# A change to a kernel

A Trainium2 kernel in raw Bass. Each change is traced through the code before it is run; then its result is given, and at the end why.

## The inputs

From the reference program:

~~~python
D_MODEL = 1024
BATCH = 1
SEQ = 512
DEPTH = 2
RET_HEADS = 4
RET_DK = 128
RET_DV = 256
RET_CHUNK = 128
SWA_Q_HEADS = 16
SWA_KV_HEADS = 2
SWA_HEAD_DIM = 64
WINDOW = 128
SWA_BLOCK = 128
D_FF = 2816
ROPE_THETA = 10000.0
NORM_EPS = 1e-6
MAX_POS_OFFSET = 1024
N_MOD = 9
RET_QK_WIDTH = RET_HEADS * RET_DK
RET_V_WIDTH = RET_HEADS * RET_DV
SWA_Q_WIDTH = SWA_Q_HEADS * SWA_HEAD_DIM
SWA_KV_WIDTH = SWA_KV_HEADS * SWA_HEAD_DIM
IN_SPLITS = (RET_QK_WIDTH, RET_QK_WIDTH, RET_V_WIDTH, RET_V_WIDTH, SWA_Q_WIDTH, SWA_KV_WIDTH, SWA_KV_WIDTH, D_MODEL, D_MODEL)
IN_COLS = sum(IN_SPLITS)
kernel_name = 'hybrid_retention_swa_macaron_adaln'
_drawn_inputs = setup_inputs
def setup_inputs(seed: int = 0) -> dict:
    key = jax.random.key(seed)
    ks = jax.random.split(key, 20)
    f32 = jnp.float32
    def dense(k, shape, fan_in, mult=1.0):
        return jax.random.normal(k, shape, f32) * (mult * fan_in ** -0.5)
    def gains(k, shape):
        return 1.0 + 0.05 * jax.random.normal(k, shape, f32)
    x = jax.random.normal(ks[0], (BATCH, SEQ, D_MODEL), f32)
    c = jax.random.normal(ks[1], (BATCH, D_MODEL), f32)
    offset = jax.random.randint(ks[2], (BATCH, 1), 0, MAX_POS_OFFSET, dtype=jnp.int32)
    positions = (offset + jnp.arange(SEQ, dtype=jnp.int32)[None, :]).astype(jnp.int32)
    return {
        'x': x,
        'c': c,
        'positions': positions,
        'norm_ffn1': gains(ks[3], (DEPTH, D_MODEL)),
        'norm_mix': gains(ks[4], (DEPTH, D_MODEL)),
        'norm_ffn2': gains(ks[5], (DEPTH, D_MODEL)),
        'final_norm': gains(ks[6], (D_MODEL,)),
        'w_ada': dense(ks[7], (DEPTH, D_MODEL, N_MOD * D_MODEL), D_MODEL, 0.5),
        'b_ada': 0.02 * jax.random.normal(ks[8], (DEPTH, N_MOD * D_MODEL), f32),
        'ffn1_w_up': dense(ks[9], (DEPTH, D_MODEL, 2 * D_FF), D_MODEL),
        'ffn1_w_down': dense(ks[10], (DEPTH, D_FF, D_MODEL), D_FF),
        'ffn2_w_up': dense(ks[11], (DEPTH, D_MODEL, 2 * D_FF), D_MODEL),
        'ffn2_w_down': dense(ks[12], (DEPTH, D_FF, D_MODEL), D_FF),
        'w_in': dense(ks[13], (DEPTH, D_MODEL, IN_COLS), D_MODEL),
        'sinks': jax.random.normal(ks[14], (DEPTH, SWA_Q_HEADS), f32),
        'w_branch_ret': dense(ks[15], (DEPTH, RET_V_WIDTH, D_MODEL), RET_V_WIDTH),
        'w_branch_swa': dense(ks[16], (DEPTH, SWA_Q_WIDTH, D_MODEL), SWA_Q_WIDTH),
        'w_out': dense(ks[17], (DEPTH, D_MODEL, D_MODEL), D_MODEL),
    }
def setup_inputs(seed=0):
    import zlib
    import numpy as np
    out = dict(_drawn_inputs(seed))
    spreads = {}
    factors = {'norm_ffn1': 5.276, 'norm_mix': 3.673, 'norm_ffn2': 5.129, 'sinks': 38.052}
    for name, (base, spread) in spreads.items():
        noise = np.random.default_rng([zlib.crc32(name.encode()), seed]).standard_normal(out[name].shape)
        drawn = base * np.exp(spread * noise) if base else spread * noise
        out[name] = jnp.asarray(drawn.astype(out[name].dtype))
    for name, factor in factors.items():
        out[name] = (out[name] * factor).astype(out[name].dtype)
    return out
~~~

## The kernel

This version passes the check below. Parts that the changes do not touch are left out, as marked.

~~~python
import numpy as np
import concourse.bass as bass
from concourse import mybir
from contextlib import ExitStack, contextmanager
D, T, DEPTH, P = 1024, 512, 2, 128
FF = 2816
KT = D // P
TT = T // P
FT = FF // P
HALF = FT // 2
RH, DV = 4, 256
QH, HD = 16, 64
EPS = 1e-6
MOD_TILES = 9 * KT
# ... lines 15 to 30 left out
JOBS, FIRST_JOBS, FIRST_PAIRS = 36, 8, 2
FIRST_BUFS, ROW_GROUPS = 4, 4
GROUPS, SCALE, SHIFT = KT // 2, 0, 1
# ... lines 34 to 58 left out
K_ID, K_COL = 0, P
K_FOLD = K_COL + 8
K_DECAY = K_FOLD + P
K_MASK = K_DECAY + RH * T
K_LATER, K_EARLIER, K_OWN, K_NONE = (K_MASK + P * n for n in range(4))
K_ALL = K_MASK + 4 * P
def constants():
# ... lines 66 to 76 left out
    for h in range(RH):
        log_gamma = np.log1p(-(2.0 ** (-5.0 - h)))
        k[:, K_DECAY + h * T:K_DECAY + (h + 1) * T] = np.where(rel >= 0, np.exp(np.maximum(rel, 0) * log_gamma), 0.0) * P ** -0.5
# ... lines 80 to 85 left out
def decoder(nc, x, c, positions, norm_ffn1, norm_mix, norm_ffn2, final_norm, w_ada, b_ada,
            ffn1_w_up, ffn1_w_down, ffn2_w_up, ffn2_w_down, w_in, sinks, w_branch_ret,
            w_branch_swa, w_out, consts, out):
# ... lines 89 to 91 left out
    with ctx:
        def sb(name, shape, dtype):
            return ctx.enter_context(nc.sbuf_tensor("sb_" + name, shape, dtype))
        def sem(name):
            return ctx.enter_context(nc.semaphore(name))
# ... lines 97 to 102 left out
        K = sb("consts", [P, K_DECAY + 3 * D], F)
# ... lines 104 to 106 left out
        vcols = sb("vector_cols", [P, 64 + 2 * MOD_TILES], F)
        c_act = sb("c_act", [P, KT], F)
        mod = sb("mod", [P, MOD_TILES], F)
        gain = sb("gain", [P, KT], F)
        half_gate = sb("half_gate", [P, KT], F)
        sink = sb("sinks", [P, DEPTH * QH], F)
# ... lines 113 to 131 left out
        vec_rows = view(6400, 384).rearrange("p (a c) -> p a c", c=P)
        xn = [view(T * k, T) for k in range(KT)]
        out_tok = view(0, 4096).rearrange("p (t d) -> p t d", d=D)
        first_raw = [view(at, 2 * D) for at in (4096, 8448, 10496)] + [K[:, K_DECAY:K_DECAY + 2 * D]]
# ... lines 136 to 149 left out
        probs_t = [[view(10496 + T * b, T).rearrange("p (a n i) -> p a n i", a=2, n=2) for b in range(2)],
                   [a.rearrange("p (a n i) -> p a n i", a=2, n=2) for a in (K[:, K_ALL:K_ALL + T], pos_f[:, :])]]
        silu_g = view(11520, 1024).rearrange("p (e t) -> p e t", e=2)
        V = XV[:, :, :].rearrange("p (h e) t -> p h (e t)", h=RH).rearrange("p h (t e) -> p h t e", e=DV)
        ident, ones = K[:, K_ID:K_ID + P], K[:, K_COL + 4:K_COL + 5]
        fold_rows = K[:, K_FOLD:K_FOLD + P]
# ... lines 156 to 162 left out
        pA = [ctx.enter_context(nc.psum_tensor(f"ps_proj{s}", [P, T], F)) for s in range(2)]
        pM = ctx.enter_context(nc.psum_tensor("ps_mid", [P, 4, T], F))
        pO = ctx.enter_context(nc.psum_tensor("ps_o", [P, T], F))
        pS = ctx.enter_context(nc.psum_tensor("ps_small", [P, T], F))
        last_banks = [pA[0], pA[1], pO, pS]
        pC, pU = pM[:, 3, :], pM[:, 2, :]
        turn_banks = [pA[0], pA[1], pM[:, 0, :], pM[:, 1, :]]
        row_banks, row_turns = [pM[:, 2 + n, 0:256] for n in range(2)], [pS[:, 256 * n:256 * (n + 1)] for n in range(2)]
        pair_banks = [pA, [pM[:, 0, :], pM[:, 1, :]]]
        first_banks = [[pA[0][:, :], pA[1][:, :]], [pM[:, 0, :], pM[:, 1, :]], [pM[:, 2, :], pM[:, 3, :]]]
        x_spill = nc.dram_tensor("x_spill", [P, KT * T], F, kind="Internal").ap()
        const_in, vec_in, tables_in = sem("const_in"), sem("vec_in"), sem("tables_in")
# ... lines 175 to 181 left out
        first_used, row_copied, row_turned, cols_made = (sem(n) for n in ("first_used", "row_copied", "row_turned", "cols_made"))
# ... lines 183 to 187 left out
        cols_ps, cols_done, c_done = sem("cols_ps"), sem("cols_done"), sem("c_done")
# ... lines 189 to 212 left out
        carrier = {"sp": sem("sp_carrier"), "pool": sem("pool_carrier"), "dve": sem("dve_carrier"), "pe": sem("pe_carrier")}
# ... lines 214 to 267 left out
        def in_next_layer(eng, l, f, work):
            if f == 0:
                work()
            else:
                if l < DEPTH - 1:
                    work()
        def in_last_layer(eng, l, work):
            if l > DEPTH - 2:
                work()
        block = ctx.enter_context(nc.Block())
        def angles(eng, st, col, n, ang, tmp):
            def op(out, in0, *a):
                st.mark(eng.tensor_scalar(out, in0, *a))
                st.wait()
            op(ang, pos_f[:, :], K[:, K_COL + col:K_COL + col + 1], None, ALU.mult)
            op(n, ang, 1.0 / TWO_PI, ROUND, ALU.mult, ALU.add)
            op(n, n, ROUND, None, ALU.subtract)
            for part in (C1, C2, C3):
                op(tmp, n, part, None, ALU.mult)
                st.mark(eng.tensor_tensor(ang, ang, tmp, ALU.subtract))
                st.wait()
# ... lines 289 to 296 stand in the diff
                    sp.sem_inc(carrier["sp"], 1)
                sp.dma_start(raw[s][:, 0:k * P].rearrange("p (k c) -> p k c", k=src.shape[1]), src).then_inc(landed[s], 16)
            def shift_load(l, name, p, srcs):
                for s in range(2):
                    sp.wait_ge(shift_made, shift_no(l, name) + 2 * p + s - 1)
                    sp.sem_inc(carrier["sp"], 1)
                    sp.dma_start(shift_raw[s].rearrange("p (k c) -> p k c", c=P), srcs[s]).then_inc(shift_in[s], 16)
            def next_shift_load(l, p):
                with sp.If(l < DEPTH - 1):
                    next_l = nc.s_assert_within(l + 1, 1, DEPTH - 1, skip_runtime_bounds_check_because="the last layer does not come here")
                    shift_load(next_l, "ffn1", p, [up_v[0][next_l, s, p] for s in range(2)])
            def ffn_loads(l, f, half):
                name, first = FFN[f]
                b0 = pair_no(l, first + half * HALF_PAIRS)
                def up(i, b, carried=False):
                    for s in range(2):
                        load(b, s, up_v[f][l, s, HALF * half + i], carried=carried)
# ... lines 314 to 318 left out
                elif f:
# ... lines 320 to 322 left out
                with sp.Fori(1 if half else 3, HALF) as i:
# ... lines 324 to 326 left out
                with sp.Fori(0, KT // 2) as j:
                    for s in range(2):
                        load(b0 + HALF + j, s, down_v[f][l, half, 2 * j + s], HALF)
            def tables():
                sp.dma_start(K[:, K_DECAY:K_ALL], consts[:, K_DECAY:]).then_inc(tables_in, 16)
                sp.dma_start(sink[:, :], sinks.rearrange("l h -> (l h)").unsqueeze(0).broadcast_to([P, DEPTH * QH])).then_inc(tables_in, 16)
            for t in range(TT):
                sp.dma_start(xtok[:, t, :], x[0, P * t:P * (t + 1), :]).then_inc(x_in[t], 16)
            ada_rows = w_ada[0].rearrange("(r p) n -> p r n", p=P)
            first_up_v = ffn1_w_up[0].rearrange("(k p) n -> p k n", p=P)
            for g in range(GROUPS):
                for kind, at in ((SCALE, D), (SHIFT, 0)):
                    n = 2 * g + kind
                    if n >= FIRST_BUFS:
                        sp.wait_ge(first_used, n - FIRST_BUFS + 1)
                    sp.dma_start(first_raw[n % FIRST_BUFS].rearrange("p (r c) -> p r c", r=KT),
                                 ada_rows[:, :, at + 256 * g:at + 256 * (g + 1)]).then_inc(first_in[n], 16)
                for s in range(2):
                    if g >= 2:
                        sp.wait_ge(first_w_lo, 2 * (g - 2) + s + 1)
                    sp.dma_start(first_w[s][g % 2].rearrange("p (k c) -> p k c", k=2),
# ... lines 348 to 350 left out
            sp.wait_ge(first_used, 2 * GROUPS)
            tables()
            with sp.Fori(0, DEPTH) as l:
                with sp.If(l > 0):
# ... lines 355 to 361 left out
                for j in range(2 * V_PAIRS):
                    if j == 4:
                        sp.wait_ge(sq_ready, 3 * KT * l + 2 * KT)
                        sp.dma_start(x_spill, XV[:, :, :].rearrange("p k t -> p (k t)")).then_inc(x_out, 16)
                    at = RV_COL + T * (j // 4)
                    load(pair_no(l, V0 + j // 2), j % 2, rv_v[l, j % 4][:, :, at:at + T], carried=j < 2)
                with sp.Fori(0, RH) as i:
# ... lines 369 to 375 left out
                with sp.Fori(0, KT) as m:
                    load(pair_no(l, GATE_S0) + m, 0, in_v[l, GS + m])
                    load(pair_no(l, GATE_S0) + m, 1, sq_v["swa"][l, m])
                sp.wait_ge(rb_ready, 4 * l + 3)
                sp.sem_inc(carrier["sp"], 1)
                for first, end in ((0, 4), (4, KT)):
                    p = first // 4
                    shift_load(l, "ffn2", p, [up_v[1][l, s, p] for s in range(2)])
                    with sp.Fori(first, end) as m:
                        load(pair_no(l, GATE_R0) + m, 0, in_v[l, GR + m])
                        load(pair_no(l, GATE_R0) + m, 1, sq_v["ret"][l, m])
                    if first == 0:
                        sp.wait_ge(split_lo, LAYER_SPLITS * l + NORM_SPLIT["ffn2"])
                        sp.wait_ge(x_out, 16 * (l + 1))
                        sp.dma_start(XV[:, :, :].rearrange("p k t -> p (k t)"), x_spill).then_inc(x_back, 16)
                with sp.Fori(0, KT // 2) as j:
# ... lines 392 to 395 left out
            for n in range(TT):
                for done, at in ((o_first, 0), (o_last, T)):
                    sp.wait_ge(done, n + 1)
                    sp.dma_start(out[0, P * n:P * (n + 1), at:at + T], out_tok[:, n, at:at + T]).then_inc(stored, 16)
            sp.wait_ge(stored, 16 * 2 * TT)
        @block.gpsimd
        def _(pool):
            st = Steps(pool, pool_step)
            pool.wait_ge(const_in, 16 * 2)
# ... lines 405 to 436 left out
            with st.loop(0, DEPTH, LAYER_SHIFTS * 2) as l:
# ... lines 438 to 470 left out
                    if i:
                        last = values_lo(i)
                    last.then_inc(head_in, 1)
                    if i:
                        sum_pairs(i - 1)
                sum_pairs(RH - 1)
                for p in range(2):
                    for s in range(2):
                        shift_products(l, "ffn2", p, s, mod_done, fold_no(l, MIX_FOLD) + 2)
                for k in range(1, ADDED + 1):
                    add_squares(3 * l + 2, k)
                with pool.If(l < DEPTH - 1):
                    for p in range(2):
                        for s in range(2):
                            shift_products(l + 1, "ffn1", p, s, mod_done, fold_no(l, NEXT_FOLD) + 2)
                for k in range(1, ADDED + 1):
                    add_squares(3 * l + 3, k)
# ... lines 488 to 493 stand in the diff
            for l in range(DEPTH):
                act.dma_start(vec_rows[0:MOD_TILES, 1 + l, :], b_ada[l].rearrange("(k p) -> k p", p=P)).then_inc(vec_in, 16)
            act.wait_ge(c_ps, 1)
            act.activation(c_act[:, :], pO[:, 0:KT], ACT.Silu).then_inc(c_done, 1)
            def split_weights(b, s, n):
                act.wait_ge(landed[s], 16 * (b + 1))
                act.wait_ge(unit_done, 2 * b + s + 1)
                act.activation(Whi[s][:, 0:n], raw[s][:, 0:n], ACT.Copy).then_inc(hi_ready, 1)
            def square(no, k, s, ready, value):
                act.wait_ge(ready, value)
                if not isinstance(no, int):
                    act.wait_ge(ss_ready, no)
                if not isinstance(k, int) or k >= 3:
                    act.wait_ge(sq_used, ADDED * no + k - 2)
                to = square_sum if isinstance(k, int) and k == 0 else squares[:, s, :]
                act.activation(to, XV[:, k, :], ACT.Square).then_inc(sq_ready, 1)
            def trig(cos, sin, col, done):
# ... lines 511 to 513 left out
                act.activation(cos[:, :], cos[:, :], ACT.Sin, scale=-1.0, bias=K[:, K_COL + 5:K_COL + 6])
                act.activation(sin[:, :], sin[:, :], ACT.Sin, scale=K[:, K_COL + col:K_COL + col + 1]).then_inc(tables_done, 1)
# ... lines 516 to 519 left out
            def load_next_layers_job(l, n):
                if l < DEPTH - 1:
# ... lines 522 to 529 left out
            def norm_hi(l, name, k, b):
# ... lines 531 to 534 left out
                elif k >= first:
# ... lines 536 to 538 left out
            def copy_row(l, name):
                act.wait_ge(rb_ready, 4 * l + NORM_NO[name] + 1)
                act.wait_ge(t_ready, LAYER_SPLITS * l + NORM_SPLIT[name] + 2)
                act.activation(rstd_row, pO[:, :], ACT.Copy).then_inc(row_ready, 1)
# ... lines 543 to 571 left out
            def ffn(l, f):
                name, first = FFN[f]
                for half in range(2):
# ... lines 575 to 577 left out
                    def up(i, n_next, load=None, split_first=True, bank=pA[0][:, :], split=True):
# ... lines 579 to 590 left out
                    if half == 0:
# ... lines 592 to 601 left out
                        up(2, UP_UNIT, job, False, bank=pA[0][:, :] if f or l else first_banks[2][0])
# ... lines 603 to 611 left out
                    def down(j, n_next, load=None):
                        end = half == 1 and isinstance(j, int) and j > 0
                        def last_square_halves(l, g):
                            act.activation(side[:, 0:1], ident[:, 0:1], ACT.Sqrt)
                            act.wait_ge(sq_used, ADDED * (3 * l + 3) + KT - 3)
                            for n, (ready, value, done) in enumerate(((half_added, 1, half_squared), (bank_free[1], g + 2, sq_ready))):
# ... lines 618 to 622 left out
                        for s in range(2):
# ... lines 624 to 627 left out
                            if end and f and l == DEPTH - 1 and s:
                                last_square_halves(l, g0 + HALF + j)
                            elif half == 1:
# ... lines 631 to 654 left out
            def copy_own(no, w, half, bank=0):
                blocks = pM[:, bank:bank + 2, :].rearrange("p a (n b j) -> p a n b j", n=2, b=2)
# ... lines 657 to 669 left out
            def swa_out(no, tile):
                act.wait_ge(o_ps, no + 1)
                act.activation(Ahi[:, KT + tile, :], pO[:, :], ACT.Copy).then_inc(o_hi, 1)
# ... lines 673 to 683 left out
            act.activation(sm[:, 124:125], ident[:, 0:1], ACT.Sqrt)
# ... lines 685 to 688 left out
            def copy_x(k):
                act.wait_ge(xt_ps, k + 1)
                act.activation(XV[:, k, :], turn_banks[k % 4][:, :], ACT.Copy).then_inc(xt_act, 1)
            def copy_first_row(n):
                act.wait_ge(first_used, n + 1)
                if n > 1:
                    act.wait_ge(row_turned, n - 1)
                act.activation(first_row[n % 2], row_banks[n % 2], ACT.Copy).then_inc(row_copied, 1)
            def first_weights(g):
                for s in range(2):
                    act.wait_ge(first_w_in[2 * g + s], 16)
                    act.activation(Ahi[:, FIRST_PAIRS + 2 * g + s, :], first_w[s][g % 2], ACT.Copy).then_inc(first_w_hi, 1)
            def first_hi(k):
                act.wait_ge(xn_shifted, k + 1)
                act.activation(normalised("ffn1", k)[0], xn[k], ACT.Copy).then_inc(split_hi, 1)
            act.wait_ge(first_v, 1)
            act.activation(rs_t[:, 0:TT], rs_v[:, 0:TT], ACT.Sqrt).then_inc(first_root, 1)
# ... lines 706 to 714 stand in the diff
                act.wait_ge(landed[s], 16 * (FIRST_PAIRS + 1))
                act.activation(Whi[s][:, 0:UP_UNIT], raw[s][:, 0:UP_UNIT], ACT.Copy).then_inc(hi_ready, 1)
            act.dma_start(pos_i[:, :], positions.broadcast_to([P, T])).then_inc(pos_in, 16)
            act.activation(sm[:, 124:125], ident[:, 0:1], ACT.Silu)
            for l in range(DEPTH):
                ffn(l, 0)
                b = pair_no(l, KV_PAIR)
                def hi(*ks):
                    for k in ks:
                        norm_hi(l, "mix", k, b)
                split_weights(b + 1, 0, UP_UNIT)
                hi(0)
                copy_row(l, "mix")
                hi(1, 2)
                split_weights(b + 1, 1, UP_UNIT)
                hi(3, 4, 5)
                split_weights(b + 2, 0, UP_UNIT)
# ... lines 732 to 744 left out
                for p in range(1, V_PAIRS):
                    if p % 2 == 1:
                        split_weights(pair_no(l, V0 + p + 1), 0, UP_UNIT)
                        for tt in range(TT):
# ... lines 749 to 753 left out
                            for h in range(2):
                                last = act.activation(V[:, 2 * (p // 2) + h, tt, :], pM[:, tt, DV * h:DV * (h + 1)],
                                                      ACT.Identity, bias=neg_mean[:, 2 * n + h:2 * n + h + 1])
                            last.then_inc(v_done, 1)
                    else:
                        act.wait_ge(sv_ps, l + 1)
                        act.activation(sv_all.rearrange("p v t d -> p t v d"), pS[:, :].rearrange("p (t v d) -> p t v d", v=2, d=HD), ACT.Copy).then_inc(sv_done, 1)
# ... lines 761 to 765 left out
                def start_query(i, s):
                    b, g = pair_no(l, HEAD0) + 3 * i, gated_no(l, HEAD0) + 3 * i
                    swap(b, s, g, LAYER_ROPES * l + 1 + 4 * i + s, pA[s], HD // 2)
                    split_weights(b + 1, s, UP_UNIT)
                def middle(i):
# ... lines 771 to 774 left out
                    swap(b + 1, 0, g + 1, rope0 + 2, pA[0], P // 2)
                    copy_own(h0 + 1, 1, 1)
                    split_weights(b + 2, 0, UP_UNIT)
                    swap(b + 1, 1, g + 1, rope0 + 3, pA[1], P // 2)
# ... lines 779 to 785 left out
                    def gate(s):
# ... lines 787 to 790 left out
                        act.activation(side, pA[s][:, :], ACT.Tanh, scale=0.5).then_inc(swapped, 1)
# ... lines 792 to 802 left out
                def tail(i, start):
# ... lines 804 to 808 left out
                    for e in range(2):
                        act.activation(probs[1][:, T * e:T * (e + 1)], pM[:, 2 + e, :], ACT.Square).then_inc(ysq, 1)
# ... lines 811 to 820 left out
                with act.Fori(0, KT // 2) as j:
                    for s in range(2):
# ... lines 823 to 826 left out
                        act.activation(side, pA[0][:, :], ACT.Tanh, scale=0.5).then_inc(bank_free[0], 1)
# ... lines 828 to 830 left out
                with act.Fori(0, KT) as m:
# ... lines 832 to 834 left out
                    act.activation(side, pA[0][:, :], ACT.Tanh, scale=0.5).then_inc(bank_free[0], 1)
# ... lines 836 to 852 left out
            act.wait_ge(rstd_ready, 4 * DEPTH + 1)
# ... lines 854 to 857 left out
        def _(dve):
# ... lines 859 to 905 left out
            def rstd_of(n, scale, ready, value, last_scale=None, sums=None):
                y, a, v = rstd[:, 0:n], rs_t[:, 0:n], rs_v[:, 0:n]
                dve.wait_ge(ready, value)
                chain = [
                    lambda: dve.tensor_scalar(v, pS[:, 0:n] if sums is None else sums, scale, EPS, ALU.mult, ALU.add),
# ... lines 911 to 929 left out
            def norm_rstd(no):
                dve.wait_ge(ss_ready, no + 1)
                dve.reduce_sum(ss_sums, pS[:, :].rearrange("p (t i) -> p t i", i=P), AX.X).then_inc(sums_done, 1)
# ... lines 933 to 941 left out
            def norm_tile(l, name, k):
                if k >= 3:
                    dve.wait_ge(split_lo, LAYER_SPLITS * l + NORM_SPLIT[name] + k - 2)
                dve.scalar_tensor_tensor(tbuf[k % 3], pO[:, :] if k < 2 else rstd_row, gain[:, k:k + 1], XV[:, k, :],
# ... lines 946 to 1007 left out
            def add_gated(s, g, b, m):
                dve.wait_ge(unit_done, 2 * b + s + 3)
                dve.scalar_tensor_tensor(XV[:, m, :], pA[s][:, :], half_gate[:, bass.ds(m, 1)], XV[:, m, :],
                                         ALU.mult, ALU.add).then_inc(bank_free[s], 1)
            def add_gated_halves(b, m):
                dve.wait_ge(unit_done, 2 * b + 4)
                for n, done in enumerate((half_added, bank_free[1])):
                    cols = slice(T // 2 * n, T // 2 * (n + 1))
                    dve.scalar_tensor_tensor(XV[:, m, cols], pA[1][:, cols], half_gate[:, m:m + 1], XV[:, m, cols],
# ... lines 1017 to 1023 left out
            def ffn(l, f):
                name, first = FFN[f]
                for half in range(2):
# ... lines 1027 to 1029 left out
                    def up(i, n_next, jobs=None, split_first=True, bank=pA[1][:, :], split=True):
# ... lines 1031 to 1046 left out
                    def next_layers_job(n):
                        if l < DEPTH - 1:
                            ada_sum_job(l, JOBS + n, n)
                    if half == 0:
# ... lines 1051 to 1063 left out
                        up(2, UP_UNIT, job, False, pA[1][:, :] if f or l else first_banks[2][1])
# ... lines 1065 to 1067 left out
                        if f == 0:
                            ada_store(fold_no(l, GATE_FOLD), FIRST_JOBS, GATE_JOBS, MOD_TILES * l + 2 * FIRST_JOBS)
                        else:
                            if l < DEPTH - 1:
                                ada_store(fold_no(l, NEXT_FOLD), 0, FIRST_JOBS, MOD_TILES * (l + 1))
                        halve_gate(l, name)
                    else:
                        own = None if f else own_job
                        def early_job(n):
                            if l < DEPTH - 1:
# ... lines 1078 to 1083 left out
                    def down(j, n_next, between=lambda: None):
                        first, end = half == 1 and isinstance(j, int) and j == 0, half == 1 and isinstance(j, int) and j == KT // 2 - 1
                        no = 3 * l + (3 if f else 1)
                        for s in range(2):
                            if end and f and l == DEPTH - 1 and s:
# ... lines 1089 to 1095 left out
                            if first and s == 0:
                                if f == 0:
                                    ada_store(fold_no(l, MIX_FOLD), mixed, MIX_JOBS, MOD_TILES * l + 2 * mixed)
                                    dve.wait_ge(mod_done, fold_no(l, MIX_FOLD) + 2)
                                    gain_of(l, "mix", no)
                                else:
                                    if l < DEPTH - 1:
# ... lines 1103 to 1129 left out
            def rope(no, side_no, ps, cos, sin, outs, s=None):
# ... lines 1131 to 1139 left out
                for to, p0, p1 in outs:
                    last = dve.tensor_tensor(to, work[p0:p1], side[p0:p1], ALU.add)
                last.then_inc(rope_done, 1)
            def maxima(no, l, i, t, half, w):
                dve.wait_ge(own_copied, no + 1)
                bank = SCORE_BANK[(t, half)]
                blocks = pM[:, bank:bank + 2, :].rearrange("p a (n b j) -> p a n b j", n=2, b=2)
                later = K[:, K_LATER:K_LATER + P].bitcast(I32)
# ... lines 1148 to 1151 left out
                else:
                    none = K[:, K_NONE:K_NONE + P].unsqueeze(1).broadcast_to([P, 2, P])
# ... lines 1154 to 1173 left out
            def probs_out(no, half):
                turned = pS[:, :].rearrange("p (a n i) -> p a n i", a=2, n=2)
                to = probs_t[half]
                own, earlier = K[:, K_OWN:K_OWN + P], K[:, K_EARLIER:K_EARLIER + P]
# ... lines 1178 to 1184 left out
            def swa_out(no, tile):
                dve.wait_ge(o_hi, no + 1)
                dve.tensor_tensor(Alo[:, KT + tile, :], pO[:, :], Ahi[:, KT + tile, :].bitcast(F), ALU.subtract).then_inc(o_done, 1)
# ... lines 1188 to 1190 left out
            def first_columns(g, kind):
                n, at, cols = 2 * g + kind, 2 * g + (KT if kind == SCALE else 0), sm[:, 126:128]
# ... lines 1193 to 1196 left out
                if kind == SCALE:
# ... lines 1198 to 1203 left out
            def scaled_x(k):
                st.mark(dve.tensor_tensor(xn[k], XV[:, k, :], pO[:, :], ALU.mult))
            def shifted_x(k):
                dve.tensor_scalar(xn[k], xn[k], gain[:, k:k + 1], mod[:, k:k + 1], ALU.mult, ALU.add).then_inc(xn_shifted, 1)
            def first_weights(g, s):
                dve.wait_ge(first_w_hi, 2 * g + s + 1)
                at = FIRST_PAIRS + 2 * g + s
                dve.tensor_tensor(Alo[:, at, :], first_w[s][g % 2], Ahi[:, at, :].bitcast(F), ALU.subtract).then_inc(first_w_lo, 1)
# ... lines 1212 to 1216 left out
            dve.wait_ge(cols_ps, 1)
            dve.tensor_copy(vcols[:, :], pS[:, 0:64 + 2 * MOD_TILES]).then_inc(cols_done, 1)
# ... lines 1219 to 1221 left out
            copy_x(2)
            dve.wait_ge(first_root, 1)
            st.mark(dve.reciprocal(y, a))
            st.wait()
            st.mark(dve.tensor_tensor(a, y, y, ALU.mult))
            st.wait()
            st.mark(dve.scalar_tensor_tensor(a, a, -0.5, v, ALU.mult, ALU.mult))
            st.wait()
            dve.scalar_tensor_tensor(y, a, 1.5, y, ALU.add, ALU.mult).then_inc(rstd_ready, 1)
            copy_x(4)
            copy_x(6)
            dve.wait_ge(xt_dve, KT // 2)
            dve.wait_ge(xt_act, KT // 2)
            dve.wait_ge(rb_ready, 1)
            scaled_x(0)
            dve.wait_ge(cols_done, 1)
            first_columns(0, SCALE)
# ... lines 1239 to 1252 stand in the diff
                    scaled_x(2 * g + 3)
            for s in range(2):
                split_weights(FIRST_PAIRS, s, UP_UNIT)
            dve.sem_inc(gain_ready, 1)
            dve.sem_inc(t_ready, KT)
            for l in range(DEPTH):
                ffn(l, 0)
                if l == 0:
                    dve.wait_ge(tables_in, 32)
                    st.mark(dve.tensor_scalar(sink[:, :], sink[:, :], -1.0, None, ALU.mult))
                    st.wait()
                b, g = pair_no(l, KV_PAIR), gated_no(l, KV_PAIR)
                def tile(k):
                    norm_tile(l, "mix", k)
                def lo(k):
                    norm_lo(l, "mix", k)
                def scaled_unit(s, to):
                    dve.wait_ge(unit_done, 2 * b + s + 3)
                    dve.tensor_tensor(to, pA[s][:, :], rstd_row, ALU.mult).then_inc(bank_free[s], 1)
# ... lines 1272 to 1282 left out
                ada_store(fold_no(l, REST_FOLD), rest, JOBS - rest, MOD_TILES * l + 2 * rest)
# ... lines 1284 to 1306 left out
                for p in range(1, V_PAIRS):
# ... lines 1308 to 1312 left out
                    else:
                        for tt in range(TT):
# ... lines 1315 to 1322 left out
                            st.mark(dve.reduce_sum(m, pM[:, tt, :].rearrange("p (h e) -> p h e", h=2), AX.X))
# ... lines 1324 to 1328 left out
                def start_query(i, s):
                    b, side0, rope0, n0 = numbers(i)
                    rope(rope0 + s, side0 + s, pA[s], cos_s, sin_s, [(sq[:, s, :], 0, P)], s)
                def middle(i):
                    b, side0, rope0, n0 = numbers(i)
                    h0 = 4 * n0
                    def retention_rope(n, tile):
                        rope(rope0 + 2 + n, side0 + 2 + n, pA[n], cos_r, sin_r, [(tile, 0, P)], n)
# ... lines 1337 to 1339 left out
                    def retention_gate(n):
                        dve.wait_ge(swapped, side0 + 4 + n + 1)
                        dve.scalar_tensor_tensor(silu_g[:, n, :], side, 1.0, pA[n][:, :], ALU.add, ALU.mult).then_inc(bank_free[n], 1)
# ... lines 1343 to 1364 left out
                def decay(i, part):
                    dve.wait_ge(st_ps, RET_PARTS * numbers(i)[3] + part + 1)
                    for n in RET_BLOCKS[part]:
                        w, (bank, at) = T - P * n, RET_AT[n]
                        last = dve.tensor_tensor(ret_s[RET_TO[n]][:, at:at + w], pM[:, bank, at:at + w], K[:, bass.ds(K_DECAY + T * i, w)], ALU.mult)
# ... lines 1370 to 1375 left out
                def tail(i, next_head):
# ... lines 1377 to 1391 left out
                    for e in range(2):
                        dve.wait_ge(ysq, 2 * n0 + e + 1)
                        dve.tensor_tensor(XV[:, 2 * i + e, :], pM[:, 2 + e, :], silu_g[:, e, :], ALU.mult).then_inc(y_free, 1)
                def first_maxima(i):
                    maxima(4 * numbers(i)[3], l, i, 0, 0, 0)
                def variance_sums(i):
                    dve.wait_ge(var_ps, numbers(i)[3] + 1)
                    dve.reduce_sum(ret_sums[:, bass.ds(TT * i, TT)], pS[:, :].rearrange("p (t e) -> p t e", e=P), AX.X).then_inc(var_done, 1)
# ... lines 1400 to 1413 left out
                def swa_gate(j, s, middle=lambda: None):
# ... lines 1415 to 1420 left out
                    dve.scalar_tensor_tensor(merged_ret[:, m, :], side, 1.0, pA[1][:, :], ALU.add, ALU.mult).then_inc(bank_free[1], 1)
# ... lines 1422 to 1425 left out
                    dve.tensor_tensor(tbuf[0], XV[:, m, :], pM[:, bass.ds(j, 1), :].rearrange("p a t -> p (a t)"), ALU.mult).then_inc(t_ready, 1)
# ... lines 1427 to 1436 left out
                with st.loop(0, KT, 0) as m:
# ... lines 1438 to 1442 left out
                    dve.scalar_tensor_tensor(work, side, 1.0, pA[1][:, :], ALU.add, ALU.mult).then_inc(bank_free[1], 1)
# ... lines 1444 to 1464 left out
            dve.wait_ge(ss_ready, 3 * DEPTH + 1)
            dve.tensor_scalar(v, pS[:, 0:TT], 1.0 / D, EPS, ALU.mult, ALU.add).then_inc(mean_ready, 1)
# ... lines 1467 to 1474 left out
            dve.wait_ge(rstd_ready, 4 * DEPTH + 1)
            for n in range(TT):
                dve.wait_ge(y_first, n + 1)
                dve.tensor_scalar(out_tok[:, n, 0:T], pM[:, n, :], rstd[:, n:n + 1], None, ALU.mult).then_inc(o_first, 1)
        @block.tensor
        def _(pe):
            pe.sem_inc(unit_done, 2)
            pe.sem_inc(y_ps, 1)
            pe.wait_ge(const_in, 16 * 2)
            pe.transpose(pO[:, 0:KT], vec_rows[0:KT, 0, :], ident[0:KT, 0:KT]).then_inc(c_ps, 1)
            pe.wait_ge(c_done, 1)
            def first_rows(n):
                tile, bank = first_raw[n % FIRST_BUFS], row_banks[n % 2]
                pe.wait_ge(first_in[n], 16)
                if n > 1:
                    pe.wait_ge(row_copied, n - 1)
                for r in range(KT):
                    a = r % ROW_GROUPS
                    last = pe.matmul(bank[32 * a:32 * (a + 1), :], c_act[:, r:r + 1].broadcast_to([P, 32]), tile[:, 256 * r:256 * (r + 1)],
                                     start=(r < ROW_GROUPS), stop=(r >= ROW_GROUPS))
                last.then_inc(first_used, 1)
            def turn_rows(n):
                pe.wait_ge(row_copied, n + 1)
                if n:
                    pe.wait_ge(cols_made, n)
                else:
                    pe.wait_ge(cols_done, 1)
                for j in range(2):
                    last = pe.transpose(row_turns[n % 2][:, P * j:P * (j + 1)], first_row[n % 2][:, P * j:P * (j + 1)], ident)
# ... lines 1504 to 1516 stand in the diff
            for k in range(KT):
                if k >= 4:
                    pe.wait_ge((xt_act if k % 2 else xt_dve), (k - 4) // 2 + 1)
# ... lines 1520 to 1527 stand in the diff
                    last = pe.transpose(pS[:, P * t:P * (t + 1)], square_sum[:, P * t:P * (t + 1)], ident)
                last.then_inc(ss_ready, 1)
            def sum_squares(no, parts=(0, 1)):
                for part in parts:
                    tile = squares[:, 1, :] if part else square_sum
                    pe.wait_ge(half_squared if part else sq_used, 1 if part else ADDED * (no + 1))
                    for t in range(TT):
                        if part and t == TT // 2:
                            pe.wait_ge(sq_ready, KT * no + KT)
                        last = pe.matmul(pS[:, t:t + 1], tile[:, P * t:P * (t + 1)], ones,
                                         start=(part == t == 0), stop=(part == 1), skip_group_check=True)
                if part:
                    last.then_inc(ss_ready, 1)
            def product(bank, s, k, hi, lo, first, last):
                w = slice(P * k, P * (k + 1))
                pe.matmul(bank, Whi[s][:, w], hi, start=first, stop=False)
                pe.matmul(bank, Whi[s][:, w], lo, start=False, stop=False)
# ... lines 1545 to 1552 left out
            def unit(b, g, s, tiles, at=0, n=KT, waits={}, used=(), after={}, bank=None, freed=None):
                start_unit(b, g if freed is None else freed, s)
                bank = pA[s][:, :] if bank is None else bank
# ... lines 1556 to 1564 left out
            def shift_sums(l, name, pairs):
                pe.wait_ge(shift_made, shift_no(l, name) + 2 * pairs)
                for n in range(2 * pairs):
                    last = pe.transpose(pU[:, P * n:P * (n + 1)], shift_acc[n], ident)
                last.then_inc(shift_ps, pairs)
            def first_pair(l, name, b, g, used=(), between=None):
                no = stage_no(l, name)
                def spread():
                    spread_rstd(4 * l + NORM_NO[name], pO, 0).then_inc(rb_ready, 1)
                unit(b, g, 0, h_tile, waits={k: (gx_lo, KT * no + k + 1) for k in range(KT)}, after={(5 if between else 4): lambda: turn_squares(no)})
                if between:
                    shift_sums(l, name, 1)
                    between()
                unit(b, g, 1, h_tile, used=used, after={(SPREAD_AT - 1 if between else SPREAD_AT): spread})
                if not between:
                    shift_sums(l, name, 2)
            def fold_jobs(fold, end, slot, n):
                pe.wait_ge(ada_part_done, end)
                pe.matmul(pC[:, 0:8 * n], fold_rows, ada_part[:, 8 * slot:8 * (slot + n)], start=True, stop=True).then_inc(ada_fold, 1)
            def spread_rstd(no, bank, at):
                pe.wait_ge(rstd_ready, no + 1)
                for t in range(TT):
                    last = pe.transpose(bank[:, P * t:P * (t + 1)], rstd[:, at + t:at + t + 1].broadcast_to([P, P]), ident)
# ... lines 1588 to 1597 stand in the diff
                    b0, g0 = pair_no(l, first + half * HALF_PAIRS), gated_no(l, first + half * HALF_PAIRS)
                    a0 = FT * (2 * l + f) + HALF * half
                    q0 = FIRST_JOBS + HALF_JOBS * half
                    def tile(k):
                        return normalised(name, k)
                    def deferred_pairs():
                        first_pair(l, name, b0, g0)
                        for s in range(2):
                            unit(b0 + 1, g0 + 1, s, h_tile, used=range(H_IN_A, KT - 1) if s else (), bank=pair_banks[1][s], freed=g0)
                        waits = {k: (split_lo, LAYER_SPLITS * l + NORM_SPLIT[name] + k + 1) for k in range(KT)}
                        unit(b0 + 2, g0 + 2, 0, tile, waits=waits, freed=g0 + 1)
                        unit(b0 + 2, g0 + 2, 1, tile, freed=g0 + 1)
                    def first_pairs_by_tile():
                        def hi_hi(g, kk, q, s):
                            k, w = 2 * g + kk, slice(256 * kk + P * q, 256 * kk + P * (q + 1))
                            pe.matmul(first_banks[q][s], Ahi[:, FIRST_PAIRS + 2 * g + s, w], tile(k)[0], start=(k == 0), stop=False)
                        def lo_hi(g, kk, q, s):
                            k, w = 2 * g + kk, slice(256 * kk + P * q, 256 * kk + P * (q + 1))
                            pe.matmul(first_banks[q][s], Alo[:, FIRST_PAIRS + 2 * g + s, w], tile(k)[0], start=False, stop=False)
                        def hi_lo(g, kk, q, s):
                            k, w = 2 * g + kk, slice(256 * kk + P * q, 256 * kk + P * (q + 1))
                            return pe.matmul(first_banks[q][s], Ahi[:, FIRST_PAIRS + 2 * g + s, w], tile(k)[1], start=False, stop=(k == KT - 1))
                        def three(g, kk, q, s):
                            hi_hi(g, kk, q, s)
                            lo_hi(g, kk, q, s)
                            return hi_lo(g, kk, q, s)
                        outs = [(s, q) for s in range(2) for q in range(FIRST_PAIRS)]
                        for g in range(GROUPS):
                            more = g < GROUPS - 1
                            pe.wait_ge(split_hi, 2 * g + 1)
                            for s, q in outs:
                                if q == 0:
                                    pe.wait_ge(first_w_hi, 2 * g + s + 1)
                                hi_hi(g, 0, q, s)
                            for s, q in outs:
                                if q == 0:
# ... lines 1634 to 1643 stand in the diff
                                last = three(g, 1, q, s)
                                if not more:
# ... lines 1646 to 1653 stand in the diff
                    if half == 0:
                        if f:
                            deferred_pairs()
                        elif l > 0:
                            deferred_pairs()
                        else:
                            first_pairs_by_tile()
                    with pe.Fori(0 if half else 3, HALF) as i:
                        for s in range(2):
                            unit(b0 + i, g0 + i, s, tile)
                    def down(j, between=lambda: None):
                        for s in range(2):
                            unit(b0 + HALF + j, g0 + HALF + j, s, a_tile, 0, HALF,
                                 {0: (act_lo, a0 + HALF), HALF - 1: (act_lo, a0 + HALF + 1)})
                            if s == 0:
                                between()
                    def fold_next():
                        if l < DEPTH - 1:
# ... lines 1672 to 1677 left out
                    elif f == 0:
# ... lines 1679 to 1684 left out
            def swa_scores(no, t, half):
# ... lines 1686 to 1688 left out
                for n in range(2):
                    blk = 2 * half + n
                    if blk:
                        for a in range(2):
                            for g in range(2):
                                p, rows = slice(HD * a, HD * (a + 1)), slice(HD * g, HD * (g + 1))
                                first, end = HD * g, P + HD * (g + 1)
                                last = pe.matmul(pM[rows, bank + a, 256 * n + first:256 * n + end],
                                                 sq[p, t, P * blk + HD * g:P * blk + HD * (g + 1)],
                                                 k_cur[p, P * blk + first:P * blk + end], start=True, stop=True)
                    else:
                        for a in range(2):
                            p = slice(HD * a, HD * (a + 1))
                            last = pe.matmul(pM[:, bank + a, P:2 * P], sq[p, t, 0:P], k_cur[p, P:2 * P], start=True, stop=True)
                last.then_inc(scores, 1)
            def swa_transposes(no, w):
                pe.wait_ge(p_ready, no + 1)
                for n in range(4):
                    last = pe.transpose(pS[:, P * n:P * (n + 1)], probs[w][:, P * n:P * (n + 1)], ident)
# ... lines 1708 to 1710 left out
            def swa_values(no, half):
                for n in range(2):
                    blk = 2 * half + n
                    for kt in range(0 if blk else 1, 2):
                        for a in range(2):
                            last = pe.matmul(pO[HD * a:HD * (a + 1), P * blk:P * (blk + 1)], sv_cur[:, blk - 1 + kt, :],
                                             probs_t[half][kt][:, a, n, :], start=(kt == (0 if blk else 1)), stop=(kt == 1))
                return last
            for l in range(DEPTH):
# ... lines 1720 to 1724 left out
                for j in range(2 * V_PAIRS):
                    b, s = pair_no(l, V0 + j // 2), j % 2
                    if j == 4:
                        pe.wait_ge(sv_biased, l + 1)
                        for t in range(TT):
                            last = pe.transpose(pS[:, P * t:P * (t + 1)], rk[:, P * t:P * (t + 1)], ident)
                        last.then_inc(sv_ps, 1)
                    pe.wait_ge(lo_ready, 2 * b + s + 3)
                    for t in range(TT):
# ... lines 1734 to 1737 left out
                        for kk in range(2):
# ... lines 1739 to 1742 left out
                            pe.matmul(pM[:, t, :], Hhi[:, k, tok], Whi[s][:, w], start=(k == 0), stop=False)
                            pe.matmul(pM[:, t, :], Hhi[:, k, tok], Wlo[s][:, w], start=False, stop=False)
                            last = pe.matmul(pM[:, t, :], Hlo[:, k, tok], Whi[s][:, w], start=False, stop=(k == KT - 1))
# ... lines 1746 to 1774 left out
                def tail(i, unit_0, unit_1, values_early):
                    b, g, rope0, n0 = numbers(i)
                    h0, o0 = 4 * n0, 2 * n0
                    def ret_scores(part):
                        for n in RET_BLOCKS[part]:
                            w, (bank, at) = T - P * n, RET_AT[n]
                            to, keys, queries = pM[:, bank, at:at + w], slice(P * n, P * (n + 1)), slice(P * n, T)
# ... lines 1782 to 1789 left out
                    def ret_values(part):
                        pe.wait_ge(s_lo_done, RET_PARTS * n0 + part + 1)
                        for n in RET_BLOCKS[part]:
                            w, at = T - P * n, RET_AT[n][1]
                            for e in range(2):
                                to, cols = pM[:, 2 + e, P * n:T], slice(P * e, P * (e + 1))
# ... lines 1796 to 1831 left out
                def variance(i):
# ... lines 1833 to 1835 left out
                    for t in range(TT):
                        last = pe.transpose(pS[:, P * t:P * (t + 1)], probs[1][:, P * t:P * (t + 1)], ident)
# ... lines 1838 to 1849 left out
                def gate_part(first, end):
                    for k in range(first, end):
                        last = product(pA[0][:, :], 0, k, *h_tile(k), k == 0, k == KT - 1)
# ... lines 1853 to 1861 left out
                for h in range(RH):
                    last = spread_rstd(4 * l + 2, pM[:, h, :], TT * h)
# ... lines 1864 to 1879 left out
            def turn(bank, n, k, first):
                return pe.transpose(bank[:, P * (k - first):P * (k - first + 1)], XV[:, k, P * n:P * (n + 1)], ident)
            half = KT // 2
            sum_squares(3 * DEPTH)
            for s in range(2):
                pe.wait_ge(bank_free[s], LAYER_GATED * DEPTH + 1)
            for n in range(TT):
                for k in range(half):
                    pe.wait_ge(z_ready, k + 1)
                    last = turn(pM[:, n, :], n, k, 0)
# ... lines 1890 to 1910 left out
~~~

## The check

Each version is built for the chip and then run in the instruction-level simulator with its race detector on. The run must end, and the outputs must be finite and agree with the reference within bounds. A version can fail by a data race, a semaphore race, a deadlock, NaN or inf, wrong values, a read of memory that it has not written, or a refusal by the build. The simulator fills memory that was never written with NaN and refuses most reads of bytes that still belong to an earlier tile.

## Change 1, to the kernel above

~~~diff
--- before.py
+++ after.py
@@ -289,8 +289,6 @@
             return eng.tensor_scalar(ang, ang, float(np.float32(-3.1415925)), float(np.float32(3.1415925)), ALU.max, ALU.min)
         @block.sync
         def _(sp):
-            sp.dma_start(K[:, 0:K_DECAY], consts[:, 0:K_DECAY]).then_inc(const_in, 16)
-            sp.dma_start(vec_rows[0:8, 0, :], c.rearrange("b (k p) -> (b k) p", p=P)).then_inc(const_in, 16)
             def load(b, s, src, k=KT, carried=False):
                 sp.wait_ge(lo_ready, 2 * b + s + 1)
                 if carried:
@@ -488,6 +486,8 @@
         @block.scalar
         def _(act):
             st = Steps(act, act_step)
+            act.dma_start(K[:, 0:K_DECAY], consts[:, 0:K_DECAY]).then_inc(const_in, 16)
+            act.dma_start(vec_rows[0:8, 0, :], c.rearrange("b (k p) -> (b k) p", p=P)).then_inc(const_in, 16)
             for n, w in enumerate((norm_ffn1, norm_mix, norm_ffn2)):
                 act.dma_start(vec_rows[8 + 16 * n:24 + 16 * n, 0, :], w.rearrange("l (k p) -> (l k) p", p=P)).then_inc(vec_in, 16)
             act.dma_start(vec_rows[56:64, 0, :], final_norm.rearrange("(k p) -> k p", p=P)).then_inc(vec_in, 16)
@@ -706,9 +706,12 @@
             for k in range(1, KT, 2):
                 copy_x(k)
             for g in range(GROUPS):
+                if g:
+                    first_weights(g)
                 copy_first_row(2 * g + SCALE)
                 copy_first_row(2 * g + SHIFT)
-                first_weights(g)
+                if g == 0:
+                    first_weights(g)
                 for kk in range(2):
                     first_hi(2 * g + kk)
             for s in range(2):
@@ -1239,14 +1242,18 @@
             scaled_x(1)
             for g in range(GROUPS):
                 if g:
+                    for s in range(2):
+                        first_weights(g, s)
                     first_columns(g, SCALE)
                 first_columns(g, SHIFT)
                 st.wait()
                 shifted_x(2 * g)
-                first_weights(g, 0)
+                if g == 0:
+                    first_weights(g, 0)
                 shifted_x(2 * g + 1)
                 first_lo(2 * g)
-                first_weights(g, 1)
+                if g == 0:
+                    first_weights(g, 1)
                 first_lo(2 * g + 1)
                 if g < GROUPS - 1:
                     scaled_x(2 * g + 2)
@@ -1504,13 +1511,14 @@
                 last.then_inc(row_turned, 1)
             def idle(n):
                 for _ in range(n):
-                    pe.matmul(pO[:, 256:512], ident, K[:, 0:256], start=True, stop=True)
-            pe.wait_ge(vec_in, 16 * (4 + DEPTH))
-            pe.transpose(pS[:, 0:64], vec_rows[0:64, 0, :], ident[0:64, 0:64])
-            for n in range(DEPTH):
-                last = pe.transpose(pS[:, 64 + MOD_TILES * n:64 + MOD_TILES * (n + 1)], vec_rows[0:MOD_TILES, 1 + n, :],
-                                    ident[0:MOD_TILES, 0:MOD_TILES])
-            last.then_inc(cols_ps, 1)
+                    pe.matmul(pA[0][:, 0:256], ident, K[:, 0:256], start=True, stop=True)
+            def turn_vectors():
+                pe.wait_ge(vec_in, 16 * (4 + DEPTH))
+                pe.transpose(pS[:, 0:64], vec_rows[0:64, 0, :], ident[0:64, 0:64])
+                for n in range(DEPTH):
+                    last = pe.transpose(pS[:, 64 + MOD_TILES * n:64 + MOD_TILES * (n + 1)], vec_rows[0:MOD_TILES, 1 + n, :],
+                                        ident[0:MOD_TILES, 0:MOD_TILES])
+                last.then_inc(cols_ps, 1)
             idle(5)
             for t in range(TT):
                 pe.wait_ge(x_in[t], 16)
@@ -1520,8 +1528,9 @@
                 for t in range(TT):
                     last = pe.transpose(turn_banks[k % 4][:, P * t:P * (t + 1)], xtok[:, t, P * k:P * (k + 1)], ident)
                 last.then_inc(xt_ps, 1)
-                if k == 5:
-                    first_rows(SCALE)
+                if k == 3:
+                    turn_vectors()
+            first_rows(SCALE)
             def turn_squares(no):
                 pe.wait_ge(sq_total, no + 1)
                 for t in range(TT):
@@ -1588,10 +1597,13 @@
                 return last
             spread_rstd(0, pO, 0).then_inc(rb_ready, 1)
             turn_rows(SCALE)
-            first_rows(SHIFT)
-            turn_rows(SHIFT)
             pe.wait_ge(xt_dve, KT // 2)
             pe.wait_ge(xt_act, KT // 2)
+            idle(2)
+            first_rows(SHIFT)
+            idle(2)
+            turn_rows(SHIFT)
+            idle(7)
             def ffn(l, f):
                 name, first = FFN[f]
                 for half in range(2):
@@ -1634,10 +1646,11 @@
                                     pe.wait_ge(first_w_lo, 2 * g + s + 1)
                                 lo_hi(g, 0, q, s)
                             pe.wait_ge(split_lo, 2 * g + 1)
-                            for s, q in outs:
+                            for n, (s, q) in enumerate(outs):
                                 hi_lo(g, 0, q, s)
                             if more:
                                 first_rows(2 * g + 2 + SCALE)
+                                first_rows(2 * g + 2 + SHIFT)
                             pe.wait_ge(split_hi, 2 * g + 2)
                             pe.wait_ge(split_lo, 2 * g + 2)
                             for n, (q, s) in enumerate((q, s) for q in range(FIRST_PAIRS) for s in range(2)):
@@ -1646,8 +1659,6 @@
                                     last.then_inc(unit_done, 1)
                                 elif n == 0:
                                     turn_rows(2 * g + 2 + SCALE)
-                                    first_rows(2 * g + 2 + SHIFT)
-                                elif n == 1:
                                     turn_rows(2 * g + 2 + SHIFT)
                         for s in range(2):
                             unit(b0 + 2, g0 + 2, s, tile, bank=first_banks[2][s], freed=g0)
~~~

### Trace

1. The diff, hunk by hunk.
- SP/ACT: the two `const_in` DMAs (`K[:, 0:K_DECAY]`, `vec_rows[0:8, 0, :]`) move from SP to the head of ACT.
- ACT loop: for g > 0, `first_weights(g)` moves ahead of both `copy_first_row` calls (`first_w_in`, `first_w_hi`, `Ahi`).
- DVE loop: for g > 0, both `first_weights(g, s)` move ahead of `first_columns(g, SCALE)` (`first_w_lo`, `Alo`).
- PE: `idle` writes `pA[0][:, 0:256]` instead of `pO`; the vector transposes into `pS` become `turn_vectors` (`vec_in`, `cols_ps`).
- PE k loop: `turn_vectors()` at k == 3; `first_rows(SCALE)` after the loop.
- PE: `first_rows(SHIFT)` and `turn_rows(SHIFT)` move behind the `xt` waits, with three new `idle` calls.
- PE g loop: `first_rows(2g+3)` follows `first_rows(2g+2)` directly; `turn_rows(2g+3)` moves from n == 1 to n == 0.

2. `const_in`. Still two increments of 16; PE and Pool wait for `16 * 2`. Are SP and ACT both allowed to issue these? The Trainium skill, "DMA: Bandwidth & Descriptors", gives plain copies to either. ACT's read of `ident` in the dummy Sqrt comes after `act.wait_ge(c_ps, 1)`, and PE raises `c_ps` only after `const_in >= 32`. SP has no printed wait on `const_in`. Closed.

3. `idle` into `pA[0]`. Operands: `ident` [128,128], `K[:, 0:256]` (inside the loaded range, K_DECAY = 128+8+128 = 264), fp32 output of 256 columns, one bank. `idle(5)` precedes the k = 0 transposes into `turn_banks[0] = pA[0]`; both are PE writes, and the Trainium skill, "PSUM — Partial Sum Buffer", states that matmuls start and complete in program order. Can the later idles meet a copy out of `pA[0]`? Bank 0 holds k = 0 and k = 4, copied on DVE; the later idles follow `pe.wait_ge(xt_dve, KT // 2)` = 4 copies. Next, `hi_hi` at k == 0 writes `first_banks[0][0] = pA[0]` with `start=(k == 0)`, clearing the idle's bits. All three idles lie before that group opens, so no sum is broken.

4. `turn_vectors` at k == 3. DVE waits `cols_ps` early, before `copy_x(2)`. Is there a cycle? PE's k = 0..3 have no `xt` wait (`if k >= 4`), so `cols_ps` is raised before PE needs `xt_dve >= 1` at k = 4. `vec_in` needs 96: three norm DMAs, `final_norm`, two `b_ada`, all issued by ACT before its first wait. No cycle.

5. Other users of `pS` near that point. DVE reads `pS[:, 0:208]` (64 + 2·72) and raises `cols_done`. PE's next printed write to `pS` is `turn_rows(0)`, behind `pe.wait_ge(cols_done, 1)`. How `first_v` and its sums are produced lies in lines left out. Were they to use `pS` after the k loop, PE's wait `xt_dve >= 2` at k = 6 follows `copy_x(2)`, which DVE issues after the `vcols` copy. The printed lines show no clash.

6. `first_rows(0)` after the loop writes `row_banks[0] = pM[:, 2, 0:256]`; `turn_banks` uses only `pM[:, 0]`, `pM[:, 1]` and `pA`. It waits on `first_in[0]` only. ACT reaches `copy_first_row(0)` after `copy_x(7)`, which needs `xt_ps >= 8`, already raised. Then `spread_rstd(0)` waits `rstd_ready`, from DVE after `first_root`, independent of rows. `turn_rows(0)` waits `row_copied >= 1`. `first_rows(1)`, `turn_rows(1)` (`row_copied >= 2`, `cols_made >= 1`) follow; DVE's `first_columns(0, SCALE)` needs only turn 0. The sequence runs through.

7. The g loop, rows. At g = 0, PE issues `first_rows(2)` (wait `row_copied >= 1`, bank `pM[:,2]`) and `first_rows(3)` (wait `row_copied >= 2`, bank `pM[:,3]`); both counts were reached before `turn_rows(1)`. At g = 2: `first_rows(6)` needs 5, `first_rows(7)` needs 6, and `turn_rows(5)` at g = 1 already waited for 6. ACT's `copy_first_row(3)` waits `first_used >= 4` and `row_turned >= 2` before overwriting `first_row[1]`. `turn_rows(2)` waits `row_copied >= 3`, `cols_made >= 2`; `turn_rows(3)` waits `row_copied >= 4`, `cols_made >= 3`. The latter means DVE has finished columns 0..2 before PE writes `pS` again, so the shared bank has one user at a time. The waits are unchanged; only positions moved.

8. SP's loads. Order: g=0: n0, n1, w(0); g=1: n2, n3, w(1); g=2: n4 (`first_used >= 1`), n5 (>= 2), w(2,s) (`first_w_lo >= s+1`); g=3: n6 (>= 3), n7 (>= 4), w(3,s) (`first_w_lo >= 3+s`). `first_rows(3)` needs `first_in[3]`, unwaited. `first_rows(5)` at g = 1 needs `first_used >= 2`, met. `first_rows(7)` at g = 2 needs `first_used >= 4` and SP past w(2,1), which needs `first_w_lo >= 2`, from DVE's g = 0. Nothing circles back.

9. Early `first_weights(g)` on ACT. Does ACT block `copy_first_row(2g)` on a load that needs that copy? g = 1: `first_w_in[2]`, `[3]` have no SP wait. g = 2: needs `first_used >= 2`, `first_w_lo >= 2`, both from g = 0 work. g = 3: SP needs `first_used >= 4` (PE g = 0) and `first_w_lo >= 4` (DVE at the top of g = 1, needing `first_w_hi >= 4` from ACT at g = 1). All come from earlier trips. The target `Ahi[:, 2 + 2g + s]` is tile 2..9, distinct per (g, s). `normalised("ffn1", k)` is defined in lines left out; relative to ACT's `first_hi`, the write stays after `first_hi(2g-1)` and before `first_hi(2g)`. Increments of `first_w_hi` keep the order (g,0), (g,1).

10. Early `first_weights(g, s)` on DVE. At g = 1 DVE waits `first_w_hi >= 3, 4` before `first_columns(1, SCALE)`. ACT raises them after `first_hi(1)`, needing `xn_shifted >= 2`, from DVE's g = 0. PE's `turn_rows(3)` needs `cols_made >= 3`, from `first_columns(1, SCALE)`, which needs only turn 2 and these weights. At g = 3 the waits are 7 and 8, met by step 9. Values 2g+s+1 still count in order, and SP's reuse of `first_w[s][g % 2]` still waits for `first_w_lo`, which follows both readers. The subtract touches `Alo`, `Ahi`, `first_w` only; its neighbours `scaled_x(2g+1)` and `first_columns` share none of these names, and the `st.wait()` before `shifted_x(2 * g)` remains.

11. Accumulation groups in the loop. `first_rows` writes `pM[:, 2]` and `pM[:, 3]`, banks apart from the open groups in `pA` and `pM[:, 0:2]`. `first_banks[2]` reuses `pM[:, 2:4]` after the loop; the last copies, n = 6, 7, are covered by `turn_rows(7)` waiting `row_copied >= 8`. `pO` no longer takes idle writes, so ACT's Silu read and DVE's `scaled_x` reads meet no new writer.

12. Weighing. No cycle turned up in any trip, semaphore counts are unchanged, and each moved access keeps a covering wait. The riskiest new access is `idle(2)` into `pA[0]`, closed by `pe.wait_ge(xt_dve, KT // 2)` just above it. Second is `turn_vectors` into `pS`, closed on printed lines by `cols_ps` and `cols_done`. The version should pass.

Verdict before the run: it passes the check (chance of passing: 80 in 100).

### Result

The version passed the check.

## Why change 1 passed

A near version failed with a data race:

~~~text
PsumBankConflict: PSUM bank conflict (core 0): Activation READ(ps_mid) and the earlier PE WRITE(ps_mid) both use PSUM bank 5, partitions 0-31, and nothing orders them: the earlier instruction is PE instruction #67 and engine Activation is only synchronized with PE instructions through #65.
Prior Instruction I-8782 :  PE Matmult out=[dt.float32@ps_mid_set+1792:[[2048, 128], [1, 256]]] in=[dt.float32@sb_consts_set:[[3336, 128], [1, 256]], dt.float32@sb_consts_set:[[3336, 128], [1, 128]]] start_tensor_calc=True stop_tensor_calc=True tile_size=(128, 128) tile_position=(0, 0) 
[cut]
~~~

From that version to this one:

~~~diff
--- before.py
+++ after.py
@@ -1512,5 +1512,5 @@
             def idle(n):
                 for _ in range(n):
-                    pe.matmul(pM[:, 3, 256:512], ident, K[:, 0:256], start=True, stop=True)
+                    pe.matmul(pA[0][:, 0:256], ident, K[:, 0:256], start=True, stop=True)
             def turn_vectors():
                 pe.wait_ge(vec_in, 16 * (4 + DEPTH))
@@ -1598,4 +1598,6 @@
             spread_rstd(0, pO, 0).then_inc(rb_ready, 1)
             turn_rows(SCALE)
+            pe.wait_ge(xt_dve, KT // 2)
+            pe.wait_ge(xt_act, KT // 2)
             idle(2)
             first_rows(SHIFT)
@@ -1603,6 +1605,4 @@
             turn_rows(SHIFT)
             idle(7)
-            pe.wait_ge(xt_dve, KT // 2)
-            pe.wait_ge(xt_act, KT // 2)
             def ffn(l, f):
                 name, first = FFN[f]
~~~

The most exposed new access is the retargeted `idle`, issued three more times among the row matmuls. It writes `pA[0][:, 0:256]`, which is `turn_banks[0]` and holds tiles k = 0 and k = 4. The waits `pe.wait_ge(xt_dve, KT // 2)` and `pe.wait_ge(xt_act, KT // 2)` stand above `idle(2)`, so all eight copies out of the turn banks are done. After that, the printed lines show only PE on `pA[0]` until `hi_hi` reopens it with `start=(k == 0)`.

The near version aimed `idle` at `pM[:, 3, 256:512]`. The message's output, `ps_mid_set+1792`, is 3·512 + 256. That bank is also `row_banks[1] = pM[:, 3, 0:256]`, which ACT reads in `copy_first_row(1)` after `first_used >= 2` alone. The message says ACT was synchronized through #65 and the idle write was #67, which matches the printed order: PE's matmuls and transposes through `first_rows(SHIFT)` number 1 + 5 + 32 + 3 + 8 + 4 + 2 + 2 + 8 = 65, so #67 is the second matmul of the `idle(2)` after it.

The deciding rule comes from the message and from the Trainium skill, "PSUM — Partial Sum Buffer": two engines on one bank and quadrant collide even at disjoint columns. The new target removes that conflict. The hoisted waits make the new target safe; the version without them is not run. On the printed lines, the earlier kernel issued only `idle(5)`, into `pO`, after `c_done`.

On a chip. No chip run of this version is shown, and a pass in the simulator leaves that open.

The trace in hindsight. Step 3 decided it. It checked who reads the idle's bank and found `pe.wait_ge(xt_dve, KT // 2)` above the new calls. Step 11 kept the row banks apart from the open groups.

The trace did not note that ACT reads `row_banks[1]` while the second `idle(2)` runs, which is what rules out `pM[:, 3]` as a target.

Step 5 rested on left-out lines for `first_v`, step 9 for `normalised`, and step 10 for the body of `first_columns`. The run settles these doubts for the simulator's check only.

To carry over. When filler matmuls are added or given a new PSUM target, list every ACT or DVE access to that whole bank, not only those columns. Confirm that a wait orders each such access against every filler call.
